# A change to a kernel

A Trainium2 kernel in Tile. Each change is traced through the code before it is run; then its result is given, and at the end why.

## The inputs

From the reference program:

~~~python
D_MODEL = 1024
BATCH = 1
SEQ = 1024
DEPTH = 1
DEC_BATCH = 8
DEC_SEQ = 16
PAST_LEN = 256
CHUNK = 64
EPS = 1e-6
CONV_W = 4
A_WIDTH = D_MODEL // 4
B_WIDTH = D_MODEL // 2
C_WIDTH = D_MODEL - A_WIDTH - B_WIDTH
A_HEADS = 4
A_HEAD_DIM = A_WIDTH // A_HEADS
LRU_C = 8.0
B_HEAD_DIM = 64
B_HEADS = B_WIDTH // B_HEAD_DIM
B_GROUPS = 2
B_HPG = B_HEADS // B_GROUPS
B_STATE = 128
B_CONV_DIM = B_WIDTH + 2 * B_GROUPS * B_STATE
C_HEADS = 4
C_KDIM = C_WIDTH // C_HEADS
C_VDIM = C_WIDTH // C_HEADS
D_FF = ((-(-8 * D_MODEL // 3)) + 255) // 256 * 256
SPLIT_SIZES = (A_WIDTH, A_WIDTH, B_WIDTH, B_CONV_DIM, B_HEADS, C_WIDTH, C_WIDTH, C_WIDTH, C_WIDTH)
SPLIT_IDX = tuple(int(v) for v in np.cumsum(SPLIT_SIZES)[:-1])
IN_COLS = sum(SPLIT_SIZES)
kernel_name = "hymba_rglru_ssd_hgrn2_stream_step"
~~~

The reference program's inputs, by name, type and shape:

~~~text
x_prompt: float32 [1, 1024, 1024]
x_sample: float32 [8, 16, 1024]
state_rglru_conv: float32 [1, 8, 3, 256]
state_rglru_h: float32 [1, 8, 256]
state_ssd_conv: float32 [1, 8, 3, 1024]
state_ssd: float32 [1, 8, 8, 64, 128]
state_hgrn: float32 [1, 8, 4, 64, 64]
norm1_w: float32 [1, 1024]
w_in: float32 [1, 1024, 3080]
rglru_conv_w: float32 [1, 4, 256]
rglru_conv_b: float32 [1, 256]
rglru_wa: float32 [1, 4, 64, 64]
rglru_ba: float32 [1, 256]
rglru_wx: float32 [1, 4, 64, 64]
rglru_bx: float32 [1, 256]
rglru_lambda: float32 [1, 256]
ssd_conv_w: float32 [1, 4, 1024]
ssd_conv_b: float32 [1, 1024]
ssd_dt_bias: float32 [1, 8]
ssd_a_log: float32 [1, 8]
ssd_d: float32 [1, 8]
ssd_norm_w: float32 [1, 512]
hgrn_lb: float32 [1, 256]
hgrn_norm_w: float32 [1, 256]
w_out: float32 [1, 1024, 1024]
norm2_w: float32 [1, 1024]
w_ffn_gate: float32 [1, 1024, 2816]
w_ffn_up: float32 [1, 1024, 2816]
w_ffn_down: float32 [1, 2816, 1024]
final_norm_w: float32 [1024]
~~~

## The kernel

This version passes the check below. Parts that the changes do not touch are left out, as marked.

~~~python
from contextlib import ExitStack
import numpy as np
import concourse.bass as bass
import concourse.tile as tile
from concourse import mybir
from concourse import bacc as _bacc
from concourse._compat import with_exitstack
from concourse.bass_utils import run_bass_kernel_spmd
F32 = mybir.dt.float32
F32R = mybir.dt.float32r
BF16 = mybir.dt.bfloat16
U8 = mybir.dt.uint8
AF = mybir.ActivationFunctionType
ALU = mybir.AluOpType
P = 128
D = 1024
KD = 8
NCHUNK = 3
TPC = 3
CH = TPC * P
NT = NCHUNK * TPC
NTOK = NT * P
NB = 8
DS = 16
DFF = 2816
NF = DFF // P
EPS = 1e-6
NLEV = 7
CORR = [1.0, 1.0 / 3, 1.0 / 5, 1.0 / 7, 1.0 / 9, 1.0 / 11, 1.0 / 13, 1.0 / 15]
V_N1, V_N2, V_CWA, V_CBA, V_BA, V_BX, V_LAM, V_CWB, V_CBB, V_FN = 0, 8, 16, 24, 26, 28, 30, 32, 64, 72
NV = 80
M_UP, M_US, M_BONE, M_SEQ, M_HS, M_RS = 0, 128, 256, 384, 392, 394
NM = 522
POS = [3, 0, 1, 2, 4, 5, 6, 7, 8]
TCARGS = dict(schedule_with_timeline_sim=True)
MPR = 2000
SB = 6
XB = 2
FM = 3
PB = dict(a=2, b=2, c=3, d=1)
TQ = 1
SQ = 1
PRI = 3000
WV = 4
# ... lines 45 to 61 left out
    return np.concatenate([np.eye(P, dtype=np.float32), np.ones((P, P), np.float32), m], 1), lev
@with_exitstack
def hybrid_step(ctx, tc, xT, xTp, vec, rows, nrow, wch, wtk0, wtk1, wout, wgate, wup, wdown,
# ... lines 65 to 67 left out
    V, S, G, T = nc.vector, nc.scalar, nc.gpsimd, nc.tensor
    dma = nc.sync.dma_start
    cp = ctx.enter_context(tc.tile_pool(name="cp", bufs=1))
    xp = ctx.enter_context(tc.tile_pool(name="xp", bufs=1))
    wp = ctx.enter_context(tc.tile_pool(name="wp", bufs=3))
    io = ctx.enter_context(tc.tile_pool(name="io", bufs=1))
    ps = ctx.enter_context(tc.tile_pool(name="ps", bufs=1, space=bass.MemoryType.PSUM))
    dp = ctx.enter_context(tc.tile_pool(name="dp", bufs=1, space=bass.MemoryType.DRAM))
    ffd = dp.tile([NF // 2, P, 7 * NTOK // 2], F32, tag="ffd", name="ffd")
    x1d = dp.tile([P, KD, NTOK], F32, tag="x1d", name="x1d")
    xbcd = dp.tile([NT, P, 8 * P], F32, tag="xbcd", name="xbcd")
    zd = dp.tile([NT, P, 512], F32, tag="zd", name="zd")
    vod = dp.tile([NT, P, 512], F32, tag="vod", name="vod")
    qkbd = dp.tile([NT, P, 6 * P], F32, tag="qkbd", name="qkbd")
    mixd = dp.tile([NCHUNK, P, 2, KD, CH], F32, tag="mixd", name="mixd")
    ad = dp.tile([72, P], F32, tag="acd", name="acd")
    p1 = tc.tile_pool(name="p1", bufs=1)
    cio = cp.tile([P, 2 * P], F32, name="cio")
    vc = cp.tile([P, NV], F32, name="vc")
    cst = cp.tile([P, 4], F32, name="cst")
# ... lines 88 to 90 left out
    ident, ones = cio[:, 0:P], cio[:, P:2 * P]
# ... lines 92 to 94 left out
    rstd1 = cp.tile([P, NT], F32, name="rstd1")
    rrow = cp.tile([P, NTOK], F32, name="rrow")
    def bank(tag, name, shape):
        n = int(np.prod(shape))
        t = ps.tile([P, 512], F32, tag=tag, name=name, bufs=PB[tag])
        v = t[:, 0:n]
        if len(shape) == 2:
            v = v.rearrange("p (a b) -> p a b", b=shape[1])
        elif len(shape) == 3:
            v = v.rearrange("p (a b c) -> p a b c", b=shape[1], c=shape[2])
        return v
    def mm(out, lhsT, rhs, start=True, stop=True):
        T.matmul(out, lhsT, rhs, start=start, stop=stop)
    def mm3(out, a, b, start, stop):
        (ah, al), (bh, bl) = a, b
        T.matmul(out, ah, bh, start=start, stop=False)
        T.matmul(out, ah, bl, start=False, stop=False)
        T.matmul(out, al, bh, start=False, stop=stop)
    def feed():
        return tc.high_priority(offset=PRI)
    wcount, pcount, bcount = [0], [0, 0], [0]
    def load_w(src, n, name, spare=False):
        raw = wp.tile([P, 1056], F32, tag="wraw", name=f"wr_{name}", bufs=2)
        if spare:
            hi, lo = [pg.tile([P, 1024], F32R, tag=t, name=f"wx_{t}") for t in ("s1p", "g1")]
        else:
            hi = wp.tile([P, 1056], F32R, tag="whi", name=f"wh_{name}")
            lo = wp.tile([P, 1056], F32R, tag="wlo", name=f"wl_{name}")
# ... lines 123 to 129 left out
    def wk(w, k, n):
        return w[0][:, k * n:(k + 1) * n], w[1][:, k * n:(k + 1) * n]
    def powc(out, x, c):
        n = x.shape[1]
        G.tensor_tensor(out, x, cst[:, c:c + 1].to_broadcast([P, n]), ALU.pow)
    def rstd_from(out, ss, n):
        V.tensor_scalar(out, ss, 1.0 / n, EPS, ALU.mult, ALU.add)
        powc(out, out, 0)
    def split(dst_hi, dst_lo, src, eng):
        S.activation(dst_hi, src, AF.Copy)
        eng.tensor_tensor(dst_lo, src, dst_hi.bitcast(F32), ALU.subtract)
    pr = p1.__enter__()
    cm = pr.tile([P, NM], F32, name="cm")
    lev = pr.tile([P, NLEV, 64], U8, name="lev")
    rw = pr.tile([P, 24], F32, name="rw")
    nwr = pr.tile([P, 768], F32, name="nwr")
    wbd = pr.tile([P, 4, P], F32, name="wbd")
# ... lines 147 to 149 left out
    st = {}
    def load_cm():
        if "cm" not in st:
            st["cm"] = dma(cio, cmat[:, 0:2 * P])
    def row_scale(rs, sq, c, name):
        load_cm()
        pc = bank("d", f"pss{name}", [TPC])
# ... lines 157 to 160 left out
        dg = io.tile([P, CH], F32, tag="tq", name=f"dg{name}", bufs=TQ)
        for i in range(TPC):
            V.tensor_scalar(dg[:, i * P:(i + 1) * P], ident, rs[:, i:i + 1], None, ALU.mult)
        pb = bank("d", f"prr{name}", [CH])
        mm(pb, ones, dg)
        V.tensor_copy(rrow[:, c * CH:(c + 1) * CH], pb)
    def add_sq(sq, x, k, name, eng):
        if k == 0:
            S.activation(sq, x, AF.Square)
        else:
            tq = io.tile([P, CH], F32, tag="tq", name=f"tq{name}_{k}", bufs=TQ)
            S.activation(tq, x, AF.Square)
            eng.tensor_tensor(sq, sq, tq, ALU.add)
    def slot(c, name, dt=F32R):
        return xp.tile([P, 2, KD, CH], dt, tag=f"hT{c}", name=name)
    def norm1(c):
# ... lines 177 to 179 left out
        for k in range(0, KD, 3):
            n = min(3, KD - k)
            x = pr.tile([P, 3, CH], F32, tag="S", name=f"xk{c}_{k}", bufs=SB)
# ... lines 183 to 195 left out
    def ch_tile(m, name):
        w = st.pop(("w", name), None) or load_w(wch[m], 1024, name)
        for c in range(NCHUNK):
            hT = st["hT", c]
            tg = "a"
            if name[0] in "fq":
                tg = "aabbccc"[pcount[0] % 7]
                pcount[0] += 1
            pm = bank(tg, f"pm{name}_{c}", [CH])
            for k in range(KD):
                mm3(pm, wk(w, k, P), (hT[:, 0, k, :], hT[:, 1, k, :]), k == 0, k == KD - 1)
            yield c, pm
    def tok_piece(w, n, name, ts=range(NT)):
        for t in ts:
            hT, i = st["hT", t // TPC], t % TPC
            pm = bank("a", f"pt{name}_{t}", [n])
            for k in range(KD):
                mm3(pm, (hT[:, 0, k, i * P:(i + 1) * P], hT[:, 1, k, i * P:(i + 1) * P]),
                    wk(w[k // 4], k % 4, n), k == 0, k == KD - 1)
            yield t, pm
    def stile(name, dt=F32):
        return pr.tile([P, NTOK], dt, tag="S", name=name, bufs=SB)
    def plain_tile(m, name):
        out = stile(name)
        for c, pm in ch_tile(m, name):
            cs = slice(c * CH, (c + 1) * CH)
            with feed():
                V.tensor_tensor(out[:, cs], pm, rrow[:, cs], ALU.mult)
        return out
    def conv_tile(m, q, cw, cb, name):
        out = stile(name)
        raw = pr.tile([P, NB * 19 + 3 + 1024], F32, tag="raw", name=f"raw{name}")
        rs = raw[:, 0:NB * 19].rearrange("p (b s) -> p b s", s=19)
# ... lines 229 to 231 left out
        for c, pm in ch_tile(m, name):
# ... lines 233 to 249 left out
    def mix_a(j):
# ... lines 251 to 261 left out
        S.activation(t4, t1, AF.Exp, bias=sp2[:, 2 + j:3 + j], scale=sp2[:, 2 + j:3 + j])
        S.activation(t1, t1, AF.Tanh, bias=sp2[:, j:j + 1], scale=sp2[:, j:j + 1])
# ... lines 264 to 271 left out
        sm = pr.tile([P, NB], F32, tag="sm", name=f"sm{j}")
# ... lines 273 to 285 left out
        S.activation(t4, t4, AF.Tanh, scale=float(np.sqrt(2.0 / np.pi)))
# ... lines 287 to 293 left out
    def to_tiles(dst, src):
        dma(dst.rearrange("t p s -> p t s"), src.rearrange("p (t s) -> p t s", s=P))
# ... lines 296 to 298 left out
        S.activation(ct, f, AF.Tanh, scale=0.5)
        S.activation(ct, ct, AF.Abs)
        S.activation(ct, ct, AF.Ln, bias=cst[:, 1:2], scale=0.5)
# ... lines 302 to 309 left out
    def proj_q(j):
        q = plain_tile(12 + j, f"q{j}")
        S.activation(q, q, AF.Silu)
        to_tiles(qkbd[:, :, j * P:(j + 1) * P], q)
    def proj_vdt():
        w = [load_w(wtk0[h], 1056, f"t0{h}") for h in range(2)]
        for t, pm in tok_piece(w, 264, "v"):
            r = rstd1[:, t:t + 1]
            sg = pr.tile([P, 256], F32, tag="stg", name=f"vs{t}", bufs=2)
            with feed():
                V.scalar_tensor_tensor(dtr[:, t * 8:t * 8 + 8], pm[:, 0:8], r, dtb, ALU.mult, ALU.add)
                S.activation(sg, pm[:, 8:264], AF.Copy, scale=r)
                dma(vod[t, :, 0:256], sg)
    def proj_gate(w, name, dst, ts=range(NT)):
        for t, pm in tok_piece(w, 256, name, ts):
            sg = pr.tile([P, 256], F32, tag="stg", name=f"gs{name}{t}", bufs=2)
            th = pr.tile([P, 256], F32, tag="th", name=f"th{name}{t}", bufs=2)
            with feed():
                S.activation(sg, pm, AF.Copy, scale=rstd1[:, t:t + 1])
                S.activation(th, sg, AF.Tanh, scale=0.5)
                V.scalar_tensor_tensor(sg, th, 1.0, sg, ALU.add, ALU.mult)
                dma(dst[t], sg)
    def proj_og():
        w = [load_w(wtk1[2, h], 1024, f"t3{h}") for h in range(2)]
        proj_gate(w, "og", vod[:, :, 256:512])
    def proj_z():
        for c in range(NCHUNK):
            for g in range(2):
                w = [load_w(wtk1[g, h], 1024, f"t1{g}{h}{c}") for h in range(2)]
                proj_gate(w, f"z{g}", zd[:, :, g * 256:g * 256 + 256], range(c * TPC, (c + 1) * TPC))
    def proj_xbc():
        for m in range(8):
            x = conv_tile(4 + m, 2 + m, [vc[:, V_CWB + j * 8 + m:V_CWB + j * 8 + m + 1] for j in range(4)],
                          vc[:, V_CBB + m:V_CBB + m + 1], f"b{m}")
            with feed():
                S.activation(x, x, AF.Silu)
            to_tiles(xbcd[:, :, m * P:(m + 1) * P], x)
    def halves(ap, m):
        v = ap.rearrange("p j (b two m) -> p (j b) two m", two=2, m=m)
        return v[:, :, 0, :], v[:, :, 1, :]
    def mix_c(t):
        samp, first = t == 0, t == 1
        qkb = pr.tile([P, 6, P], F32, tag="ld1", name=f"qkb{t}", bufs=2)
        dma(qkb.rearrange("p a s -> p (a s)"), qkbd[t])
        vo = pr.tile([P, 512], F32, tag="ld2", name=f"vo{t}", bufs=2)
# ... lines 355 to 359 left out
        for lg in range(l0, NLEV, 2):
            ls = range(lg, min(lg + 2, NLEV))
            W = pr.tile([P, 2, 2, P], F32, tag="W", name=f"W{t}_{lg}", bufs=2)
# ... lines 363 to 370 left out
            Q = qbd[(lg // 2) % 2]
# ... lines 372 to 387 left out
        qe = pr.tile([P, 2, P], F32, tag="qe", name=f"qe{t}")
        ke = pr.tile([P, 2, P], F32, tag="ke", name=f"ke{t}")
# ... lines 390 to 393 left out
        d0 = pr.tile([P, 4], F32, tag="d0", name=f"d0{t}")
# ... lines 395 to 397 left out
        ebl = pr.tile([P, 2, nb], F32, tag="ebl", name=f"ebl{t}")
        bv = bt.rearrange("p j (b s) -> p (j b) s", s=w)
# ... lines 400 to 405 left out
        qx = pr.tile([P, 2, P], F32, tag="qx", name=f"qx{t}")
# ... lines 407 to 411 left out
        kt = pr.tile([P, 256], F32, tag="kt", name=f"kt{t}")
        S.activation(kt, pk.rearrange("p a b -> p (a b)"), AF.Copy)
        po = [bank("c", f"po{t}_{r}", [2, 64]) for r in range(2)]
        if samp:
            sc0 = pr.tile([P, 2, NB, 64], F32, tag="S", name="sc0", bufs=SB)
# ... lines 417 to 430 left out
        if samp:
            V.tensor_tensor(sc0.rearrange("p j b v -> p (j b) v"), sc0.rearrange("p j b v -> p (j b) v"),
                            ebl.rearrange("p j b -> p (j b)").unsqueeze(2).to_broadcast([P, 16, 64]), ALU.mult)
            for j in range(2):
                pn = bank("c", f"pnc{j}", [NB, 64])
                for hh in range(2):
                    h = 2 * j + hh
                    for b in range(0, NB, 4):
                        vm = pr.tile([P, 4, 64], F32, tag="th", name=f"vm{h}{b}", bufs=2)
# ... lines 440 to 455 left out
        o = pr.tile([P, 4, 64], F32, tag="oc", name=f"oc{t}")
# ... lines 457 to 461 left out
        ss = pr.tile([P, 1], F32, tag="ssc", name=f"ssc{t}", bufs=2)
# ... lines 463 to 466 left out
        pm = bank("d", f"pmc{t}", [2, P])
        for j in range(2):
            T.transpose(pm[:, j, :], of[:, j * P:(j + 1) * P], ident)
        mo = pr.tile([P, 2, 2, P], F32R, tag="mo", name=f"mo{t}")
# ... lines 471 to 491 left out
    NH = 8 * NT
    def ssd_steps():
# ... lines 494 to 497 left out
        pb = bank("d", "pacs", [2, NH])
# ... lines 499 to 509 left out
        at = pr.tile([NH, P], F32, tag="sm2", name="acT")
        V.tensor_copy(at, pt[0:NH, :])
        dma(ad, at)
        dab = pr.tile([P, NB, 8], F32, tag="oc", name="dab")
# ... lines 514 to 518 left out
    def mix_b(t, last):
        samp, first = t == 0, t == 1
# ... lines 521 to 523 left out
        cs = slice(i * P, (i + 1) * P)
        bcount[0] += 1
        if bcount[0] % 2:
            wk6 = [pr.tile([P, 1024], F32, tag="S", name=f"wb{t}_{j}", bufs=SB) for j in range(6)]
# ... lines 528 to 534 left out
        for g in range(2):
            L = wk6[2][:, g * 512:g * 512 + 512].rearrange("p (h s) -> p h s", s=P)
# ... lines 537 to 554 left out
        for g in range(2):
            L = Lg[g]
# ... lines 557 to 566 left out
        if samp:
            for b in range(NB):
# ... lines 569 to 575 left out
                bm = pr.tile([P, 2, P], F32, tag="ke", name=f"bm{b}")
# ... lines 577 to 596 left out
        py = bank("c", f"py{t}", [8, 64])
        for h in range(8):
            mm(py[:, h, :], Lg[h // 4][:, h % 4, :], xd[:, h, :])
        if not first:
            for g in range(2):
                V.tensor_tensor(xq[:, g * 4:g * 4 + 4, :], pis[g].rearrange("p (h d) -> p h d", d=64),
                                ex[:, t * 8 + g * 4:t * 8 + g * 4 + 4].unsqueeze(2).to_broadcast([P, 4, 64]),
                                ALU.mult)
            G.tensor_tensor(yv, yv, xq, ALU.add)
# ... lines 606 to 608 left out
        ss = pr.tile([P, 2], F32, tag="ssb", name=f"ssb{t}", bufs=2)
        jk = xq.rearrange("p h d -> p (h d)")
        for g in range(2):
            S.activation(jk[:, g * 256:g * 256 + 256], yf[:, g * 256:g * 256 + 256], AF.Square,
                         accum_out=ss[:, g:g + 1])
        rstd_from(ss, ss, 256)
        for g in range(2):
            V.scalar_tensor_tensor(yf[:, g * 256:g * 256 + 256], yf[:, g * 256:g * 256 + 256], ss[:, g:g + 1],
                                   nwr[:, g * 256:g * 256 + 256], ALU.mult, ALU.mult)
        pm = bank("d", f"pmb{t}", [4, P])
        for k in range(4):
            T.transpose(pm[:, k, :], yf[:, k * P:(k + 1) * P], ident)
        if last:
            mT = st["mT", c]
            split(mT[:, 0, 2:6, cs], mT[:, 1, 2:6, cs], pm, V)
        else:
            mo = wk6[5].bitcast(F32R).rearrange("p (a k s) -> p a k s", a=2, s=P)
            split(mo[:, 0], mo[:, 1], pm, V)
            for hl in range(2):
                dma(mixd[c, :, hl, 2:6, cs], mo[:, hl].bitcast(F32))
        if t == NT - 1:
            dma(o_psb, Sb)
    def mixt(c):
        mT = slot(2 - c, f"mT{c}")
        st["mT", c] = mT
        for hl in range(2):
            for ks in ((0, 2), (6, 8)):
                G.dma_start(mT[:, hl, ks[0]:ks[1], :], mixd[c, :, hl, ks[0]:ks[1], :])
        for hl in range(2):
            G.dma_start(mT[:, hl, 2:6, 0:2 * P], mixd[c, :, hl, 2:6, 0:2 * P])
    def w_out(c):
        mT = st["mT", c]
        cs = slice(c * CH, (c + 1) * CH)
        sq = io.tile([P, CH], F32, tag="sq", name=f"sq2{c}", bufs=SQ)
        for m in range(KD):
            if m % 3 == 0:
                xg = io.tile([P, 1280], F32, tag="xTin", name=f"xr{c}_{m}", bufs=XB)
                n = min(3, KD - m)
                dma(xg[:, 0:n * CH], xTp[c, :, m * CH:(m + n) * CH])
            xr = xg[:, m % 3 * CH:(m % 3 + 1) * CH]
            w = load_w(wout[m], 1024, f"o{m}{c}")
            pm = bank("a", f"pw{c}_{m}", [CH])
            for k in range(KD):
                mm3(pm, wk(w, k, P), (mT[:, 0, k, :], mT[:, 1, k, :]), k == 0, k == KD - 1)
            with feed():
                V.tensor_tensor(xr, xr, pm, ALU.add)
                dma(x1d[:, m, cs], xr)
                add_sq(sq, xr, m, f"2{c}", V)
        r = io.tile([P, TPC], F32, tag="r2", name=f"r2_{c}", bufs=2)
        row_scale(r, [sq], c, f"2{c}")
    with feed():
        dma(vc, vec)
        st["w", "f0"] = load_w(wch[14], 1024, "f0")
        norm1(0)
    dma(cm, cmat[:, 2 * P:])
    levf = pr.tile([P, NLEV, 64], F32, tag="raw", name="levf")
    dma(levf, clev)
    V.tensor_copy(lev, levf)
    dma(rw, rows.to_broadcast([P, 24]))
    dma(nwr, nrow.to_broadcast([P, 768]))
    G.memset(wbd, 0.0)
    for hh in range(2):
        dma(wbd[hh * 64:hh * 64 + 64, :, hh * 64:hh * 64 + 64], wabd[hh * 64:hh * 64 + 64])
    cvs = pr.tile([P, 10, NB, 3], F32, name="cvs")
    dma(cvs[:, 0:2], sca)
    dma(cvs[:, 2:10], scb)
    cvp = pr.tile([P, 10, 3], F32, name="cvp")
    h0t = pr.tile([P, 2, NB], F32, name="h0t")
    dma(h0t, h0)
    hca = pr.tile([P, 2], F32, name="hca")
    hb = cp.tile([P, 4], F32, name="hb")
    V.tensor_scalar(hb, vc[:, V_BA:V_BA + 4], 0.5, None, ALU.mult)
    spt = pr.tile([P, 4 * NH], F32, name="spt")
    nl = cp.tile([P, 4], F32, name="nl")
    V.tensor_scalar(nl[:, 0:2], vc[:, V_LAM:V_LAM + 2], -1.0, None, ALU.mult)
    softplus(nl[:, 2:4], nl[:, 0:2], spt, 2)
    sp2 = cp.tile([P, 4], F32, name="sp2")
    V.tensor_scalar(sp2[:, 0:2], nl[:, 2:4], 2.0, None, ALU.mult)
    V.tensor_scalar(sp2[:, 2:4], nl[:, 2:4], -4.0, None, ALU.mult)
    arow = cp.tile([P, 8], F32, name="arow")
    G.tensor_tensor(arow, cst[:, 2:3].to_broadcast([P, 8]), rw[:, 8:16], ALU.pow)
    V.tensor_scalar(arow, arow, -1.0, None, ALU.mult)
    Sb = pr.tile([P, 512], F32, name="Sb")
    Sc = pr.tile([P, 2, 64], F32, name="Sc")
    att_c = [pr.tile([P, 4, P], F32, name=f"attc{j}") for j in range(2)]
    for a in att_c:
        G.memset(a, 0.0)
    qbd = [pr.tile([P, 2, 2, 2, 64], F32, name=f"qbd{j}") for j in range(2)]
    for a in qbd:
        G.memset(a, 0.0)
    zw = [pr.tile([P, 2, 240], F32, name=f"zw{j}") for j in range(2)]
    for a in zw:
        G.memset(a, 0.0)
    dtr = pr.tile([P, NH], F32, name="dtr")
    sml = pr.tile([P, 6, NH], F32, name="sml")
    etb = pr.tile([P, NB, 8], F32, name="etb")
    with feed():
        norm1(1)
        norm1(2)
# ... lines 708 to 726 left out
    st["ws"] = xp.tile([P, 6, 1024], F32, tag="hT0", name="ws")
    st["s0f"] = xp.tile([P, NB, 512], F32, tag="hT1", name="s0f")
    dma(st["s0f"], s0b)
    for c in range(NCHUNK):
        ts = [POS.index(c * TPC + i) for i in range(TPC)]
        for t in ts:
            if t == ts[-1]:
                mixt(c)
            with tc.high_priority(offset=MPR):
                mix_b(t, t == ts[-1])
        if c == 1:
# ... lines 738 to 740 left out
    pg = ctx.enter_context(tc.tile_pool(name="p2", bufs=1))
    BN, BO = (256, 320), (0, 512)
    B0 = [pg.tile([P, 2, 7, 256], F32R, tag=f"b0_{k}", name=f"b0_{k}") for k in range(4)]
    B1 = []
    B11, B21, B22, T1, T4, T2, T3 = range(7)
    def b_part(s, k, hl, lo, n):
        if s == 0:
            return B0[k][:, hl, lo:lo + n, :]
        u = k * 2 + hl
        if lo < 3:
            t, o = (0, u * 3) if u < 5 else (1, 0) if u == 5 else (2, (u - 6) * 3)
        else:
            t, o = (0, 15) if u == 0 else (1, 3 + (u - 1) * 4) if u < 5 else (2, 6 + (u - 5) * 4)
        o += lo - (3 if lo >= 3 else 0)
        return B1[t][:, o * 320:(o + n) * 320].rearrange("p (j s) -> p j s", s=320)
    def build(s):
        n, o = BN[s], BO[s]
        if s == 0:
            x0 = xp.tile([P, 4, 4, 256], F32, tag="hT2", name="x0")
        else:
            B1.extend(xp.tile([P, 19 * 320], F32R, tag=f"hT{j}", name=f"b1_{j}") for j in range(3))
        for k in range(4):
            if s == 0:
                t = x0[:, k]
            else:
                t = (pg if k % 3 == 0 else io).tile([P, 1280], F32, tag=("xb", "xTin", "xTin")[k % 3], name=f"xb{k}",
                                                    bufs=(1, XB, XB)[k % 3])
                t = t.rearrange("p (j s) -> p j s", s=n)
            for j, kk, h in ((0, k, 0), (1, k + 4, 0), (2, k + 4, 1), (3, k, 1)):
                dma(t[:, j, :], x1d[:, kk, o + h * n:o + h * n + n])
                V.scalar_tensor_tensor(t[:, j, :], t[:, j, :], n2[:, kk:kk + 1], rrow[:, o + h * n:o + h * n + n],
                                       ALU.mult, ALU.mult)
            split(b_part(s, k, 0, 0, 3), b_part(s, k, 1, 0, 3), t[:, 0:3, :], V if s else G)
            for d, x, z in ((0, 3, 0), (3, 2, 3), (2, 2, 0), (1, 1, 2)):
                V.tensor_tensor(t[:, d, :], t[:, x, :], t[:, z, :], ALU.subtract)
            split(b_part(s, k, 0, 3, 4), b_part(s, k, 1, 3, 4), t, V)
    def a_parts(w, pair, name, single):
        def pairs(src, nm, eng=G):
            hi = wp.tile([P, 1056], F32R, tag="whi", name=f"ah_{nm}")[:, 0:1024]
            lo = wp.tile([P, 1056], F32R, tag="wlo", name=f"al_{nm}")[:, 0:1024]
            split(hi, lo, src, eng)
            return hi, lo
        with feed():
            ra, rb = [wp.tile([P, 1056], F32, tag="wraw", name=f"wr_{name}{j}", bufs=2)[:, 0:1024] for j in range(2)]
            for j, r in enumerate((ra, rb)):
                dma(r, w[2 * pair + j])
            s1 = pg.tile([P, 512], F32, tag="s1", name=f"s1_{name}")
            s1p = pg.tile([P, 2, 512], F32R, tag="s1p", name=f"s1p_{name}")
            g0 = pairs(ra, f"{name}0")
            V.tensor_tensor(s1, rb[:, 0:512], rb[:, 512:1024], ALU.add)
            V.tensor_tensor(rb[:, 0:512], ra[:, 0:512], rb[:, 0:512], ALU.subtract)
            V.tensor_tensor(ra[:, 0:512], s1, ra[:, 0:512], ALU.subtract)
            V.tensor_tensor(ra[:, 512:1024], ra[:, 512:1024], ra[:, 0:512], ALU.subtract)
            g2 = pairs(ra, f"{name}2")
            g1 = pairs(rb, f"{name}1", V if single else G)
            split(s1p[:, 0, :], s1p[:, 1, :], s1, V)
        def half(g, j):
            return g[0][:, j * 512:j * 512 + 512], g[1][:, j * 512:j * 512 + 512]
        return dict(A11=half(g0, 0), A12=half(g0, 1), S1=(s1p[:, 0, :], s1p[:, 1, :]), S3=half(g1, 0),
                    A22=half(g1, 1), S2=half(g2, 0), S4=half(g2, 1))
    def gate_up(pair, ss, tag):
        gt = {s: pg.tile([P, 2, 2, BN[s]], F32, tag=f"g{s}", name=f"g{s}_{tag}") for s in ss}
        for w, up in ((wgate, False), (wup, True)):
            nm = f"{'gu'[up]}{tag}"
            tm = {}
            for s in ss:
                tm[s] = [pg.tile([P, BN[s]], F32, tag=f"pt{s}{j}", name=f"pt{s}{j}_{nm}") for j in range(3)]
            A = a_parts(w, pair, nm, len(ss) == 1)
            def prod(a, b, s):
                pm = bank("abcabcdc"[pcount[0] % 8], f"p{a}{s}_{nm}", [BN[s]])
                pcount[0] += 1
                for k in range(4):
                    ks = slice(k * P, (k + 1) * P)
                    mm3(pm, (A[a][0][:, ks], A[a][1][:, ks]),
                        (b_part(s, k, 0, b, 1)[:, 0, :], b_part(s, k, 1, b, 1)[:, 0, :]), k == 0, k == 3)
                return pm
            def out(s, i, h, x, pm):
                g, u = gt[s][:, i, h, :], tm[s][0]
                if up:
                    V.tensor_tensor(u, x, pm, ALU.add)
                    G.tensor_tensor(g, g, u, ALU.mult)
                else:
                    V.tensor_tensor(g, x, pm, ALU.add)
                    S.activation(g, g, AF.Silu)
            for sp in ((1,), (0,)) if up and pair == NF // 2 - 1 else (ss,):
                for s in sp:
                    S.activation(tm[s][0], prod("A11", B11, s), AF.Copy)
                for s in sp:
                    V.tensor_tensor(tm[s][1], tm[s][0], prod("S2", T2, s), ALU.add)
                for s in sp:
                    out(s, 0, 0, tm[s][0], prod("A12", B21, s))
                for s in sp:
                    V.tensor_tensor(tm[s][2], tm[s][1], prod("S3", T3, s), ALU.add)
                for s in sp:
                    pm = prod("S1", T1, s)
                    V.tensor_tensor(tm[s][1], tm[s][1], pm, ALU.add)
                    out(s, 1, 1, tm[s][2], pm)
                for s in sp:
                    out(s, 1, 0, tm[s][2], prod("A22", T4, s))
                for s in sp:
                    out(s, 0, 1, tm[s][1], prod("S4", B22, s))
        for s in ss:
            n, o = BN[s], 7 * BO[s] // 2
            b11, b12, b21, b22 = [gt[s][:, i, h, :] for i in range(2) for h in range(2)]
            t1, t2, t3 = tm[s]
            V.tensor_tensor(t1, b12, b11, ALU.subtract)
            V.tensor_tensor(t3, b22, b12, ALU.subtract)
            V.tensor_tensor(t2, b22, t1, ALU.subtract)
            V.tensor_tensor(b12, b21, t2, ALU.subtract)
            dma(ffd[pair, :, o:o + 4 * n], gt[s].rearrange("p i h s -> p (i h s)"))
            for j in range(3):
                dma(ffd[pair, :, o + (4 + j) * n:o + (5 + j) * n], tm[s][j])
    w_out(2)
    build(0)
    gate_up(0, (0,), "0a")
    build(1)
    gate_up(0, (1,), "0b")
    for pair in range(1, NF // 2):
        gate_up(pair, (0, 1), str(pair))
    E = [xp.tile([P, 6144], F32R, tag=f"hT{j}", name=f"e{j}") for j in range(3)]
    AS = [pg.tile([P, 3584], F32R, tag=f"b0_{k}", name=f"as{k}") for k in range(4)]
    GRP = [(0,)] + [(f, f + 1) for f in range(1, NF // 2, 2)]
    D11, DT4, D21, D22, DT1, DT2, DT3 = range(7)
    A11, A12, A22, S2, S4, S1, S3 = range(7)
    def a_view(g, mp):
        nf = len(GRP[g])
        if g == 0:
            v = (E[2][:, 3584:5376], AS[3][:, 0:1792], AS[3][:, 1792:3584], AS[2][:, 0:1792])[mp]
        else:
            v = AS[mp]
        return v.rearrange("p (a f o s) -> p a f o s", a=2, f=nf, s=P)
    def b_part2(s, j, q, m):
        n = BN[s]
        if s == 1 or j == 0:
            v = E[j if s else 2][:, 0:14 * n].rearrange("p (a o s) -> p a o s", a=2, s=n)
            return v[:, 0, q:q + m], [(q, v[:, 1, q:q + m])]
        hi = E[2][:, 3584:5376].rearrange("p (o s) -> p o s", s=n)
        l0 = E[1][:, 4480:6016].rearrange("p (o s) -> p o s", s=n)
        l1 = E[2][:, 5376:5632].rearrange("p (o s) -> p o s", s=n)
        e = min(q + m, 6)
        return hi[:, q:q + m], ([(q, l0[:, q:e])] if q < 6 else []) + ([(6, l1)] if q + m == 7 else [])
    def stage(n, name):
        k = pcount[1] % 4
        pcount[1] += 1
        if k == 3 and n <= NTOK:
            return rrow[:, 0:n]
        if k == 1:
            return pg.tile([P, 1280], F32, tag="xb", name=name)[:, 0:n]
        return io.tile([P, 1280], F32, tag="xTin", name=name, bufs=XB)[:, 0:n]
    def prep_b(g, s):
        n, o = BN[s], 7 * BO[s] // 2
        with feed():
            for j, f in enumerate(GRP[g]):
                for q, m in ((0, 4), (4, 3)):
                    t = stage(m * n, f"fr{g}{s}{j}{q}")
                    dma(t, ffd[f, :, o + q * n:o + (q + m) * n])
                    t = t.rearrange("p (o s) -> p o s", s=n)
                    hi, ls = b_part2(s, j, q, m)
                    S.activation(hi, t, AF.Copy)
                    for q2, lo in ls:
                        m2 = lo.shape[1]
                        (G if q else V).tensor_tensor(
                            lo, t[:, q2 - q:q2 - q + m2], hi[:, q2 - q:q2 - q + m2].bitcast(F32), ALU.subtract)
    def prep_a(g, mp):
        fs = GRP[g]
        t = stage(512 * len(fs), f"wd{g}_{mp}")
        v = a_view(g, mp)
        with feed():
            dma(t, wdown[mp, :, fs[0] * 512:(fs[0] + len(fs)) * 512])
            t = t.rearrange("p (f q s) -> p f q s", q=4, s=P)
            split(v[:, 0, :, 0:3], v[:, 1, :, 0:3], t[:, :, 0:3], V)
            V.tensor_tensor(t[:, :, 2], t[:, :, 3], t[:, :, 2], ALU.add)
            V.tensor_tensor(t[:, :, 3], t[:, :, 0], t[:, :, 3], ALU.subtract)
            V.tensor_tensor(t[:, :, 0], t[:, :, 2], t[:, :, 0], ALU.subtract)
            V.tensor_tensor(t[:, :, 1], t[:, :, 1], t[:, :, 0], ALU.subtract)
            split(v[:, 0, :, 3:7], v[:, 1, :, 3:7], t, G)
    acc = {}
    def acc_slots():
        u = {0: [], 1: []}
        for tag, n in (("whi", 3), ("wlo", 3), ("wraw", 2)):
            for j in range(n):
                t = wp.tile([P, 1056], F32, tag=tag, name=f"ac_{tag}{j}", **(dict(bufs=2) if tag == "wraw" else {}))
                u[1] += [t[:, i * 320:(i + 1) * 320] for i in range(3)]
        for tag, w, n in (("s1", 512, 2), ("s1p", 1024, 4), ("g0", 1024, 4), ("g1", 1280, 5),
                          ("pt00", 256, 1), ("pt01", 256, 1), ("pt02", 256, 1), ("pt10", 320, 1), ("pt11", 320, 1),
                          ("pt12", 320, 1), ("tq", CH, 1), ("sq", CH, 1), ("ac", 256, 1)):
            t = (io if tag in ("tq", "sq") else pg).tile([P, w], F32, tag=tag, name=f"ac_{tag}")
            u[0] += [t[:, i * 256:(i + 1) * 256] for i in range(n)]
        for s in range(2):
            for mp in range(4):
                for a in range(6):
                    acc[s, mp, a] = u[s][mp * 6 + a]
    C11, U2, W7, Y5, C12, C21 = range(6)
    def products(g, s, mp):
        nf = len(GRP[g])
        first, final = g == 0, g == len(GRP) - 1
        av = a_view(g, mp)
        bv = []
        for j in range(nf):
            bv.append([(x[:, 0], ls[0][1][:, 0]) for x, ls in (b_part2(s, j, b, 1) for b in range(7))])
        c11, u2, w7, y5, c12, c21 = [acc[s, mp, a] for a in range(6)]
        def prod(a, b):
            pm = bank("abcabcdc"[pcount[0] % 8], f"pd{g}_{s}{mp}{a}", [BN[s]])
            pcount[0] += 1
            for j in range(nf):
                mm3(pm, (av[:, 0, j, a], av[:, 1, j, a]), bv[j][b], j == 0, j == nf - 1)
            return pm
        def add(x, pm, new=None):
            with feed():
                if first and new is not None:
                    if new is S:
                        S.activation(x, pm, AF.Copy)
                    else:
                        V.tensor_copy(x, pm)
                else:
                    V.tensor_tensor(x, x, pm, ALU.add)
        pm = prod(A11, D11)
        add(c11, pm, S)
        add(u2, pm, V)
        add(u2, prod(S2, DT2))
        add(w7, prod(S3, DT3), S)
        if final:
            with feed():
                V.tensor_tensor(w7, w7, u2, ALU.add)
                G.tensor_tensor(c21, c21, w7, ALU.add)
        add(y5, prod(S1, DT1), S)
        if final:
            with feed():
                V.tensor_tensor(w7, w7, y5, ALU.add)
                V.tensor_tensor(y5, y5, u2, ALU.add)
                V.tensor_tensor(c12, c12, y5, ALU.add)
        add(c12, prod(S4, D22), V)
        add(c21, prod(A22, DT4), V)
        add(c11, prod(A12, D21))
    def residual(s, mp):
        n = BN[s]
        xr = stage(4 * n, f"xr3{s}{mp}")
        dma(xr.rearrange("p (i s) -> p i s", i=2), x1d[:, 2 * mp:2 * mp + 2, BO[s]:BO[s] + 2 * n])
        x11, x12, x21, x22 = [xr[:, i * n:(i + 1) * n] for i in range(4)]
        G.tensor_tensor(x21, x21, x22, ALU.subtract)
        for a, x in ((C11, x11), (C12, x12), (C21, x21), (W7, x22)):
            G.tensor_tensor(acc[s, mp, a], acc[s, mp, a], x, ALU.add)
    def final_out(s, mp, i, h):
        return acc[s, mp, ((C11, C12), (C21, W7))[i][h]]
    def squares(s, mp):
        n = BN[s]
        if mp == 0:
            st["sq"] = pg.tile([P, 1280], F32, tag="xb", name=f"t3{s}")
        with feed():
            for h in (1, 0):
                for i in range(2):
                    x = final_out(s, mp, i, h)
                    sq = acc[s, 0, (U2, Y5)[h]]
                    if mp == 0 and i == 0:
                        S.activation(sq, x, AF.Square)
                    else:
                        k = h * 2 + i
                        t = st["sq"][:, k * n:(k + 1) * n]
                        S.activation(t, x, AF.Square)
                        (V if (s == 0 and mp == 3 and h == 0) else G).tensor_tensor(sq, sq, t, ALU.add)
                    S.activation(x, x, AF.Copy, scale=fn[:, 2 * mp + i:2 * mp + i + 1])
    def stats(s, h):
        n = BN[s]
        sq = acc[s, 0, (U2, Y5)[h]]
        parts = [(o, min(P, n - o)) for o in range(0, n, P)]
        pc = bank("d", f"pf{s}{h}", [len(parts)])
        rs = io.tile([P, len(parts)], F32, tag="r2", name=f"r3{s}{h}", bufs=2)
        dg = io.tile([P, 1280], F32, tag="xTin", name=f"dg{s}{h}", bufs=XB)[:, 0:n]
        for i, (o, w) in enumerate(parts):
            mm(pc[0:w, i:i + 1], sq[:, o:o + w], ones[:, 0:1])
        for w, a, b in ((P, 0, n // P),) + (((64, n // P, n // P + 1),) if n % P else ()):
            V.tensor_scalar(rs[0:w, a:b], pc[0:w, a:b], 1.0 / D, EPS, ALU.mult, ALU.add)
            G.tensor_tensor(rs[0:w, a:b], rs[0:w, a:b], cst[0:w, 0:1].to_broadcast([w, b - a]), ALU.pow)
        for i, (o, w) in enumerate(parts):
            V.tensor_scalar(dg[0:w, o:o + w], ident[0:w, 0:w], rs[0:w, i:i + 1], None, ALU.mult)
        pb = bank("d", f"pr{s}{h}", [n])
        for i, (o, w) in enumerate(parts):
            mm(pb[:, o:o + w], ones[0:w, :], dg[0:w, o:o + w])
        cs = slice(BO[s] + h * n, BO[s] + h * n + n)
        V.tensor_copy(rrow[:, cs], pb)
    def scale_out(s, h):
        n = BN[s]
        cs = slice(BO[s] + h * n, BO[s] + h * n + n)
        for m in range(KD):
            x = final_out(s, m // 2, m % 2, h)
            (G if m % 3 == 1 or s and m % 2 else V).tensor_tensor(x, x, rrow[:, cs], ALU.mult)
            dma(y[:, m, cs], x)
    prep_b(0, 1)
    for mp in range(4):
        prep_a(0, mp)
    acc_slots()
    prep_b(0, 0)
    for g in range(len(GRP)):
        final = g == len(GRP) - 1
        for s in (1, 0):
            for mp in range(4):
                products(g, s, mp)
                if final:
                    squares(s, mp)
                    if s == 0 and mp < 3:
                        for f in (lambda: (stats(1, 1), stats(1, 0)), lambda: scale_out(1, 1), lambda: scale_out(1, 0))[mp:mp + 1]:
                            f()
                elif s == 0:
                    for q in ((0, 1, (), (2, 3)) if g == 0 else range(4))[mp:mp + 1]:
                        for x in np.atleast_1d(q):
                            prep_a(g + 1, int(x))
            if 0 < g < len(GRP) - 1:
                residual(s, g - 1)
            if not final:
                prep_b(g + 1, s)
    for h in (1, 0):
        with feed():
            stats(0, h)
            scale_out(0, h)
def _lay(i):
    a = {k: np.ascontiguousarray(np.asarray(v)) for k, v in i.items()}
    cc = np.concatenate
    def vecs(*xs):
        return cc([np.asarray(x).reshape(-1, P) for x in xs], 0).T
    xs = a["x_sample"].reshape(1, P, D)
    xtok = cc([xs, a["x_prompt"].reshape(8, P, D)], 0)
    xT, xTp = [v.reshape(NCHUNK, CH, KD, P).transpose(0, 3, 2, 1).reshape(NCHUNK, P, KD * CH)
               for v in (xtok, xtok[np.argsort(POS)])]
    w = a["w_in"][0]
    def cht(w, c0, n):
        return w[:, c0:c0 + n].reshape(KD, P, n // P, P).transpose(2, 1, 0, 3).reshape(n // P, P, KD * P)
    def tok(w):
        n = w.shape[1]
        return w.reshape(2, 4, P, n).transpose(0, 2, 1, 3).reshape(2, P, 4 * n)
    wch = cc([cht(w, 0, 512), cht(w, 1024, 1024), cht(w, 2056, 512)], 0)
    wtk0 = tok(cc([w[:, 2048:2056], w[:, 2568:2824]], 1))
    wtk1 = np.stack([tok(w[:, 512:768]), tok(w[:, 768:1024]), tok(w[:, 2824:3080])])
    wo = a["w_out"][0]
    wout = cht(wo, 0, D)
    vec = vecs(a["norm1_w"], a["norm2_w"], a["rglru_conv_w"], a["rglru_conv_b"], a["rglru_ba"], a["rglru_bx"],
               a["rglru_lambda"], a["ssd_conv_w"], a["ssd_conv_b"], a["final_norm_w"])
    rows = cc([a["ssd_dt_bias"], a["ssd_a_log"], a["ssd_d"]], 1)
    nrow = cc([a["ssd_norm_w"], a["hgrn_norm_w"]], 1)
    wabd = np.stack([a["rglru_wa"][0].reshape(2, P, 64), a["rglru_wx"][0].reshape(2, P, 64)])
    wabd = wabd.reshape(4, P, 64).transpose(1, 0, 2)
    sca = a["state_rglru_conv"][0].reshape(NB, 3, 2, P).transpose(3, 2, 0, 1)
    scb = a["state_ssd_conv"][0].reshape(NB, 3, 8, P).transpose(3, 2, 0, 1)
    h0 = a["state_rglru_h"][0].reshape(NB, 2, P).transpose(2, 1, 0)
    s0b = a["state_ssd"][0].reshape(NB, 512, P).transpose(2, 0, 1)
    s0c = a["state_hgrn"][0].reshape(NB, 2, P, 64).transpose(2, 1, 0, 3)
    wd = a["w_ffn_down"][0].reshape(NF // 2, 2, P, 4, 2, P).transpose(3, 2, 0, 4, 1, 5)
    wd = wd.reshape(4, P, NF // 2, 4, P)[:, :, :, [0, 1, 3, 2]].reshape(4, P, NF // 2 * 512)
    cmat, clev = _consts()
    return [xT, xTp, vec, rows, nrow, wch, wtk0, wtk1, wout,
            cht(a["w_ffn_gate"][0], 0, DFF), cht(a["w_ffn_up"][0], 0, DFF), wd,
            wabd, sca, scb, h0, s0b, s0c, cmat, clev]
_OUTS = [(P, KD, NTOK), (P, 2, 3), (P, 2), (P, 8, 3), (P, 512), (P, 2, 64),
         (P, 2, NB, 3), (P, 2, NB), (P, 8, NB, 3), (P, NB, 512), (P, 2, NB, 64)]
def _unlay(o):
    yy, pca, ph, pcb, psb, psc, sca, sh, scb, ssb, ssc = o
    yy = yy.transpose(2, 1, 0).reshape(NT, P, D)[POS].reshape(NTOK, D)
    return (yy[P:].reshape(1, 1024, D), yy[:P].reshape(NB, DS, D),
            pca.transpose(2, 1, 0).reshape(1, 1, 3, 256), ph.T.reshape(1, 1, 256),
            pcb.transpose(2, 1, 0).reshape(1, 1, 3, 1024), psb.T.reshape(1, 1, 8, 64, 128),
            psc.transpose(1, 0, 2).reshape(1, 1, 4, 64, 64),
            sca.transpose(2, 3, 1, 0).reshape(1, NB, 3, 256), sh.transpose(2, 1, 0).reshape(1, NB, 256),
            scb.transpose(2, 3, 1, 0).reshape(1, NB, 3, 1024),
            ssb.transpose(1, 2, 0).reshape(1, NB, 8, 64, 128),
            ssc.transpose(2, 1, 0, 3).reshape(1, NB, 4, 64, 64))
def kernel(**inputs):
    arrays = [np.ascontiguousarray(x) for x in _lay(inputs)]
    nc = _bacc.Bacc("TRN2", target_bir_lowering=False, num_devices=1)
    feed, aps = {}, []
    for j, x in enumerate(arrays):
        name = f"in_{j}_dram"
        feed[name] = x
        aps.append(nc.dram_tensor(name, x.shape, mybir.dt.from_np(x.dtype), kind="ExternalInput").ap())
    outs = []
    for j, s in enumerate(_OUTS):
        outs.append(nc.dram_tensor(f"out_{j}_dram", s, F32, kind="ExternalOutput").ap())
    with tile.TileContext(nc, **TCARGS) as tc:
        hybrid_step(tc, *aps, *outs)
    r = run_bass_kernel_spmd(nc, [feed], core_ids=[0]).results[0]
    return tuple(np.ascontiguousarray(v) for v in _unlay([np.asarray(r[f"out_{j}_dram"]) for j in range(len(_OUTS))]))
~~~

## The check

Each version is built for the chip and then run in the instruction-level simulator with its race detector on. The run must end, and the outputs must be finite and agree with the reference within bounds. A version can fail by a data race, a semaphore race, a deadlock, NaN or inf, wrong values, a read of memory that it has not written, or a refusal by the build. The simulator fills memory that was never written with NaN and refuses most reads of bytes that still belong to an earlier tile. Tile gives a tile its slot at its first write; tiles of one tag take their slots in the order in which the code first writes them, while other ready work may be reordered; a deadlock over slots is found when the kernel is built.

## Change 1, to the kernel above

~~~diff
--- before.py
+++ after.py
@@ -841,6 +841,9 @@
                     out(s, 0, 1, tm[s][1], prod("S4", B22, s))
         for s in ss:
             n, o = BN[s], 7 * BO[s] // 2
+            if pair == 0:
+                dma(ffd[pair, :, o:o + 4 * n], gt[s].rearrange("p i h s -> p (i h s)"))
+                continue
             b11, b12, b21, b22 = [gt[s][:, i, h, :] for i in range(2) for h in range(2)]
             t1, t2, t3 = tm[s]
             V.tensor_tensor(t1, b12, b11, ALU.subtract)
@@ -859,16 +862,11 @@
         gate_up(pair, (0, 1), str(pair))
     E = [xp.tile([P, 6144], F32R, tag=f"hT{j}", name=f"e{j}") for j in range(3)]
     AS = [pg.tile([P, 3584], F32R, tag=f"b0_{k}", name=f"as{k}") for k in range(4)]
-    GRP = [(0,)] + [(f, f + 1) for f in range(1, NF // 2, 2)]
+    NG = NF // 4 + 1
     D11, DT4, D21, D22, DT1, DT2, DT3 = range(7)
     A11, A12, A22, S2, S4, S1, S3 = range(7)
-    def a_view(g, mp):
-        nf = len(GRP[g])
-        if g == 0:
-            v = (E[2][:, 3584:5376], AS[3][:, 0:1792], AS[3][:, 1792:3584], AS[2][:, 0:1792])[mp]
-        else:
-            v = AS[mp]
-        return v.rearrange("p (a f o s) -> p a f o s", a=2, f=nf, s=P)
+    def a_view(mp):
+        return AS[mp].rearrange("p (a f o s) -> p a f o s", a=2, f=2, s=P)
     def b_part2(s, j, q, m):
         n = BN[s]
         if s == 1 or j == 0:
@@ -890,7 +888,7 @@
     def prep_b(g, s):
         n, o = BN[s], 7 * BO[s] // 2
         with feed():
-            for j, f in enumerate(GRP[g]):
+            for j, f in enumerate((2 * g - 1, 2 * g)):
                 for q, m in ((0, 4), (4, 3)):
                     t = stage(m * n, f"fr{g}{s}{j}{q}")
                     dma(t, ffd[f, :, o + q * n:o + (q + m) * n])
@@ -902,11 +900,10 @@
                         (G if q else V).tensor_tensor(
                             lo, t[:, q2 - q:q2 - q + m2], hi[:, q2 - q:q2 - q + m2].bitcast(F32), ALU.subtract)
     def prep_a(g, mp):
-        fs = GRP[g]
-        t = stage(512 * len(fs), f"wd{g}_{mp}")
-        v = a_view(g, mp)
+        t = stage(1024, f"wd{g}_{mp}")
+        v = a_view(mp)
         with feed():
-            dma(t, wdown[mp, :, fs[0] * 512:(fs[0] + len(fs)) * 512])
+            dma(t, wdown[mp, :, (2 * g - 1) * 512:(2 * g + 1) * 512])
             t = t.rearrange("p (f q s) -> p f q s", q=4, s=P)
             split(v[:, 0, :, 0:3], v[:, 1, :, 0:3], t[:, :, 0:3], V)
             V.tensor_tensor(t[:, :, 2], t[:, :, 3], t[:, :, 2], ALU.add)
@@ -931,19 +928,50 @@
                 for a in range(6):
                     acc[s, mp, a] = u[s][mp * 6 + a]
     C11, U2, W7, Y5, C12, C21 = range(6)
+    A0 = E[2][:, 2048:6144].rearrange("p (m a q s) -> p m a q s", m=4, a=2, s=P)
+    def b0_view(s):
+        n = BN[s]
+        return E[2 if s == 0 else 0][:, 0:8 * n].rearrange("p (a q s) -> p a q s", a=2, s=n)
+    def prep0_b(s):
+        n, o = BN[s], 7 * BO[s] // 2
+        v = b0_view(s)
+        with feed():
+            t = stage(4 * n, f"fr0{s}")
+            dma(t, ffd[0, :, o:o + 4 * n])
+            split(v[:, 0], v[:, 1], t.rearrange("p (q s) -> p q s", s=n), V)
+    def prep0_a(j):
+        with feed():
+            t = stage(1024, f"wd0_{j}")
+            for i in range(2):
+                dma(t[:, i * 512:(i + 1) * 512], wdown[2 * j + i, :, 0:512])
+            v = A0[:, 2 * j:2 * j + 2]
+            split(v[:, :, 0], v[:, :, 1], t.rearrange("p (m q s) -> p m q s", m=2, s=P), (V, G)[j])
+    def products0(s, mp):
+        bv = b0_view(s)
+        for i, h, a in ((0, 0, C11), (1, 1, W7), (0, 1, C12), (1, 0, C21)):
+            pm = bank("abcabcdc"[pcount[0] % 8], f"pd0_{s}{mp}{a}", [BN[s]])
+            pcount[0] += 1
+            for k in range(2):
+                q = ((0, 1), (3, 2))[i][k]
+                mm3(pm, (A0[:, mp, 0, q], A0[:, mp, 1, q]), (bv[:, 0, 2 * k + h], bv[:, 1, 2 * k + h]), k == 0, k == 1)
+            x = acc[s, mp, a]
+            with feed():
+                if a == C21:
+                    V.tensor_tensor(x, pm, acc[s, mp, W7], ALU.subtract)
+                else:
+                    S.activation(x, pm, AF.Copy)
     def products(g, s, mp):
-        nf = len(GRP[g])
-        first, final = g == 0, g == len(GRP) - 1
-        av = a_view(g, mp)
+        first, final = g == 1, g == NG - 1
+        av = a_view(mp)
         bv = []
-        for j in range(nf):
+        for j in range(2):
             bv.append([(x[:, 0], ls[0][1][:, 0]) for x, ls in (b_part2(s, j, b, 1) for b in range(7))])
         c11, u2, w7, y5, c12, c21 = [acc[s, mp, a] for a in range(6)]
         def prod(a, b):
             pm = bank("abcabcdc"[pcount[0] % 8], f"pd{g}_{s}{mp}{a}", [BN[s]])
             pcount[0] += 1
-            for j in range(nf):
-                mm3(pm, (av[:, 0, j, a], av[:, 1, j, a]), bv[j][b], j == 0, j == nf - 1)
+            for j in range(2):
+                mm3(pm, (av[:, 0, j, a], av[:, 1, j, a]), bv[j][b], j == 0, j == 1)
             return pm
         def add(x, pm, new=None):
             with feed():
@@ -955,10 +983,10 @@
                 else:
                     V.tensor_tensor(x, x, pm, ALU.add)
         pm = prod(A11, D11)
-        add(c11, pm, S)
+        add(c11, pm)
         add(u2, pm, V)
         add(u2, prod(S2, DT2))
-        add(w7, prod(S3, DT3), S)
+        add(w7, prod(S3, DT3))
         if final:
             with feed():
                 V.tensor_tensor(w7, w7, u2, ALU.add)
@@ -969,8 +997,8 @@
                 V.tensor_tensor(w7, w7, y5, ALU.add)
                 V.tensor_tensor(y5, y5, u2, ALU.add)
                 V.tensor_tensor(c12, c12, y5, ALU.add)
-        add(c12, prod(S4, D22), V)
-        add(c21, prod(A22, DT4), V)
+        add(c12, prod(S4, D22))
+        add(c21, prod(A22, DT4))
         add(c11, prod(A12, D21))
     def residual(s, mp):
         n = BN[s]
@@ -991,33 +1019,41 @@
                 for i in range(2):
                     x = final_out(s, mp, i, h)
                     sq = acc[s, 0, (U2, Y5)[h]]
-                    if mp == 0 and i == 0:
-                        S.activation(sq, x, AF.Square)
-                    else:
-                        k = h * 2 + i
-                        t = st["sq"][:, k * n:(k + 1) * n]
-                        S.activation(t, x, AF.Square)
-                        (V if (s == 0 and mp == 3 and h == 0) else G).tensor_tensor(sq, sq, t, ALU.add)
+                    k = h * 2 + i
+                    t = sq if mp == 0 and i == 0 else st["sq"][:, k * n:(k + 1) * n]
+                    S.activation(t, x, AF.Square)
+                    if mp < 3 and (mp or i):
+                        G.tensor_tensor(sq, sq, t, ALU.add)
                     S.activation(x, x, AF.Copy, scale=fn[:, 2 * mp + i:2 * mp + i + 1])
-    def stats(s, h):
+    def stats(s):
         n = BN[s]
-        sq = acc[s, 0, (U2, Y5)[h]]
-        parts = [(o, min(P, n - o)) for o in range(0, n, P)]
-        pc = bank("d", f"pf{s}{h}", [len(parts)])
-        rs = io.tile([P, len(parts)], F32, tag="r2", name=f"r3{s}{h}", bufs=2)
-        dg = io.tile([P, 1280], F32, tag="xTin", name=f"dg{s}{h}", bufs=XB)[:, 0:n]
-        for i, (o, w) in enumerate(parts):
-            mm(pc[0:w, i:i + 1], sq[:, o:o + w], ones[:, 0:1])
-        for w, a, b in ((P, 0, n // P),) + (((64, n // P, n // P + 1),) if n % P else ()):
-            V.tensor_scalar(rs[0:w, a:b], pc[0:w, a:b], 1.0 / D, EPS, ALU.mult, ALU.add)
-            G.tensor_tensor(rs[0:w, a:b], rs[0:w, a:b], cst[0:w, 0:1].to_broadcast([w, b - a]), ALU.pow)
-        for i, (o, w) in enumerate(parts):
+        dg = io.tile([P, 1280], F32, tag="xTin", name=f"dg{s}", bufs=XB)[:, 0:2 * n]
+        parts = [(h, o, min(P, n - o)) for h in range(2) for o in range(0, n, P)]
+        parts = sorted(parts, key=lambda p: -p[2])
+        pc = bank("d", f"pf{s}", [len(parts)])
+        rs = io.tile([P, len(parts)], F32, tag="r2", name=f"r3{s}", bufs=2)
+        for i, (h, o, w) in enumerate(parts):
+            sq = [acc[s, 0, (U2, Y5)[h]]] + [st["sq"][:, k * n:(k + 1) * n] for k in (2 * h, 2 * h + 1)]
+            for j, x in enumerate(sq):
+                mm(pc[0:w, i:i + 1], x[:, o:o + w], ones[:, 0:1], j == 0, j == 2)
+        nf = sum(p[2] == P for p in parts)
+        for w, a, b in ((P, 0, nf), (64, nf, len(parts))):
+            if a < b:
+                V.tensor_scalar(rs[0:w, a:b], pc[0:w, a:b], 1.0 / D, EPS, ALU.mult, ALU.add)
+                G.tensor_tensor(rs[0:w, a:b], rs[0:w, a:b], cst[0:w, 0:1].to_broadcast([w, b - a]), ALU.pow)
+        for i, (h, o, w) in enumerate(parts):
+            o += h * n
             V.tensor_scalar(dg[0:w, o:o + w], ident[0:w, 0:w], rs[0:w, i:i + 1], None, ALU.mult)
-        pb = bank("d", f"pr{s}{h}", [n])
-        for i, (o, w) in enumerate(parts):
-            mm(pb[:, o:o + w], ones[0:w, :], dg[0:w, o:o + w])
-        cs = slice(BO[s] + h * n, BO[s] + h * n + n)
-        V.tensor_copy(rrow[:, cs], pb)
+        for h in range(2):
+            pb = bank("d", f"pr{s}{h}", [n])
+            for i, (hh, o, w) in enumerate(parts):
+                if hh == h:
+                    mm(pb[:, o:o + w], ones[0:w, :], dg[0:w, h * n + o:h * n + o + w])
+            cs = slice(BO[s] + h * n, BO[s] + h * n + n)
+            if h:
+                S.activation(rrow[:, cs], pb, AF.Copy)
+            else:
+                V.tensor_copy(rrow[:, cs], pb)
     def scale_out(s, h):
         n = BN[s]
         cs = slice(BO[s] + h * n, BO[s] + h * n + n)
@@ -1025,33 +1061,38 @@
             x = final_out(s, m // 2, m % 2, h)
             (G if m % 3 == 1 or s and m % 2 else V).tensor_tensor(x, x, rrow[:, cs], ALU.mult)
             dma(y[:, m, cs], x)
-    prep_b(0, 1)
-    for mp in range(4):
-        prep_a(0, mp)
+    prep0_b(1)
+    for j in range(2):
+        prep0_a(j)
     acc_slots()
-    prep_b(0, 0)
-    for g in range(len(GRP)):
-        final = g == len(GRP) - 1
+    prep0_b(0)
+    for g in range(NG):
+        final = g == NG - 1
         for s in (1, 0):
             for mp in range(4):
+                if g == 0:
+                    products0(s, mp)
+                    if s == 1:
+                        prep_a(1, mp)
+                    continue
                 products(g, s, mp)
                 if final:
+                    if s == 0 and mp == 0:
+                        with feed():
+                            stats(1)
                     squares(s, mp)
-                    if s == 0 and mp < 3:
-                        for f in (lambda: (stats(1, 1), stats(1, 0)), lambda: scale_out(1, 1), lambda: scale_out(1, 0))[mp:mp + 1]:
-                            f()
+                    if s == 0 and 0 < mp < 3:
+                        scale_out(1, 2 - mp)
                 elif s == 0:
-                    for q in ((0, 1, (), (2, 3)) if g == 0 else range(4))[mp:mp + 1]:
-                        for x in np.atleast_1d(q):
-                            prep_a(g + 1, int(x))
-            if 0 < g < len(GRP) - 1:
+                    prep_a(g + 1, mp)
+            if 0 < g < NG - 1:
                 residual(s, g - 1)
             if not final:
                 prep_b(g + 1, s)
-    for h in (1, 0):
-        with feed():
-            stats(0, h)
-            scale_out(0, h)
+    with feed():
+        stats(0)
+        scale_out(0, 1)
+        scale_out(0, 0)
 def _lay(i):
     a = {k: np.ascontiguousarray(np.asarray(v)) for k, v in i.items()}
     cc = np.concatenate
~~~

### Trace

1. The diff, hunk by hunk.
 - `gate_up`: for `pair == 0`, only `gt[s]` goes to `ffd[0, :, o:o+4n]`, then `continue`.
 - `GRP` becomes `NG`; `a_view(mp)` always returns `AS[mp]` (tags `b0_k`) with f=2.
 - `prep_b` and `prep_a` use pairs `2g-1, 2g` and columns `(2g-1)*512:(2g+1)*512`.
 - New `A0` (E[2] words 2048:6144), `b0_view`, `prep0_b`, `prep0_a`, `products0`: tags hT0 and hT2, staging slots, PSUM tags a to d, `acc`.
 - `products`: `first` is g==1; C11, W7, C12 and C21 now always add.
 - `squares`: the mp=3 squares stay in `st["sq"]` (tag xb).
 - `stats(s)`: both halves in one `pc` (tag d), three matmuls per column, `dg` of 2n words, `rs` up to 6 columns, a ScalarE copy to `rrow` for h=1.
 - The driver loop and the tail are reordered.

2. Group coverage. NF=22, so `NG = 22//4+1 = 6`. Groups 1..5 take pairs (1,2), (3,4), (5,6), (7,8), (9,10), and group 0 takes pair 0, which makes 11 pairs. For g=1, `wdown` columns are 512:1536; for g=5 they are 4608:5632, the end of the 11*512 columns. `residual(s, g-1)` runs for g=1..4, giving mp 0..3. The coverage is complete.

3. Does pair 0's DRAM data have the layout that the reader assumes? `gt[s]` is [P, i, h, n], written as `p (i h s)`, so q = 2i+h. Here i is the f tile, which is the contraction index of the down product. `prep0_b` reads `ffd[0, :, o:o+4n]`, and `products0` takes `bv[:, 0, 2*k+h]`, the same order. For s=1, o=1792 and 4n=1280, up to 3072; for s=0 it is 0:1024. The dropped words, n slots 4..6, are read only by `prep_b`, whose smallest f is now 1. Nothing reads unwritten DRAM. The skipped subtractions overwrote `b12` in place, so the plain blocks now survive until the DMA.

4. Weight indices. `_lay` gives (mp, p, pair, i*2+k, s) permuted by [0,1,3,2]: position 0=(0,0), 1=(0,1), 2=(1,1), 3=(1,0). `q = ((0, 1), (3, 2))[i][k]` picks (0,0),(0,1) for i=0 and (1,0),(1,1) for i=1. The product is C[i,h] = sum over k of A[i,k]B[k,h], in mm3 form with start at k=0 and stop at k=1. That is the plain block product.

5. Are the seeds consistent with the later recombination? In the final group the outputs are C22 = w7+u2+y5, C21 = c21+w7+u2, C12 = c12+y5+u2 and C11 = c11. A plain contribution must therefore put C22 into w7, C12 into c12, C11 into c11 and C21−C22 into c21. The tuple `(0,0,C11),(1,1,W7),(0,1,C12),(1,0,C21)` does this, the last by `V.tensor_tensor(x, pm, acc[s, mp, W7], ALU.subtract)`, with W7 written two turns earlier. `residual` uses the same rule with x21−x22. At g=1, `add(c11, pm)`, `add(w7, ...)`, `add(c12, ...)` and `add(c21, ...)` add to seeded data, while `add(u2, pm, V)` and `add(y5, ..., S)` copy, since those two were not seeded. No accumulator is read unwritten.

6. SBUF views. `A0` is 4096 words = 4*2*4*128. `b0_view(0)` is E[2][0:2048], which ends where A0 starts. `b0_view(1)` is E[0][0:2560]. In `prep0_a(j)`, `v[:, :, 0]` is [P,2,4,128], matching `t` as (m q s); its two DMAs fill words 0:512 and 512:1024 with mp 2j and 2j+1. Three free dimensions fit the 3-D patterns of a two-tensor op, and `prep_a` already has that rank. `AS[mp]` is 3584 = 2*2*7*128.

7. Can `prep_b(1, s)` overwrite group 0 operands too early? For g=0, s=1 the code issues `products0(1, 0..3)` with `prep_a(1, 0..3)`, then `prep_b(1, 1)`, which writes E[0][0:4480] and E[1][0:4480]. Neither touches A0 or `b0_view(0)`. Then come `products0(0, 0..3)` and `prep_b(1, 0)`, which writes E[2][0:5632] and E[1][4480:6016]. All E[2] readers precede it in code, and Tile tracks write-after-read on each tile. `prep_a(1, mp)` writes AS, which group 0 never reads; its tag `b0_k` waits only for the last B0 reads in pair 10.

8. Slot order of the accumulators. For s=1, whi0 holds indices 0..2, whi1 3..5, whi2 6..8. First writes are C11 at 0 (whi0), C12 at 4 (whi1), C11 at 6 (whi2), then C12 at 10 in wlo0. Later tiles follow in list order, and each tag has as many buffers as accumulator tiles. The old occupants are `a_parts` tiles with no later reader. For s=0 the tags each hold one tile. No cycle forms.

9. Staging. `stage` calls: fr01 k=0 (xTin, 1280), wd0_0 k=1 (xb), wd0_1 k=2 (xTin), fr00 k=3 with n=1024 ≤ 1152, so `rrow[:, 0:1024]`. The last scale read of rrow is in `build(1)`, earlier in code. A later 1280-word request at k=3 fails `n <= NTOK` and takes xTin. Each staged tile is consumed before any further stage call depends on it.

10. `squares`. For mp=0, i=0, `t = sq`; the other five squares of mp 0..2 are added by GpSimd under `mp < 3 and (mp or i)`. For mp=3 the two squares stay at k=2h and 2h+1. `stats` sums `sq` and exactly these two slices, 8 squares per half. 4*320=1280 fits the xb tile. `sq` aliases U2 and Y5 of mp 0, whose last recombination reads are in `products(5, s, 0)`, just before.

11. Is `st["sq"]` still the s=1 tile when `stats(1)` reads it? At g=5, s=0, mp=0 the code runs products, `stats(1)`, then `squares(0, 0)`, which rebinds it. Tag xb has one buffer, and t3 for s=0 is first written after the s=1 readers in code. No stage call occurs in group 5. No deadlock arises here.

12. `stats(1)` by hand. The sorted parts are (0,0,128), (0,128,128), (1,0,128), (1,128,128), (0,256,64), (1,256,64); nf=4. `rs[0:128, 0:4]` and `rs[0:64, 4:6]` match the written parts of `pc`, and reads of the last two columns are limited to w=64. `dg` slices for h=1 start at 320, 448, 576 and end at 640; `pb` reads the same ones, since the earlier `o +=` only rebinds. For s=0, nf=4 of 4, so `a < b` skips the 64-row case. `rs` of 24 bytes stays in the 32-byte padding that 12 bytes took.

13. Accumulation in one bank: columns of `pc` form successive groups of three in bank d. The Trainium skill's PSUM page states that a `first_mm` clears the written bits of the whole bank for its quadrants. Could column 1's start fall between column 0's j=1 and j=2, whose `st["sq"]` operand comes late? In program order column 0 stops before column 1 starts, and two TensorE instructions on one bank of a tile keep queue order under Tile. MATMULs complete in program order as well. The data of a finished column survives the clear, which touches bits only. This rests on that queue-order statement.

14. Bank d has one buffer: `pc`, then `pb` h=0, then `pb` h=1, each first written after the previous one's readers in code. Products share tag d and wait the same way; `pc` depends only on s=1 squares already issued. The h=1 copy by ScalarE writes rrow[832:1152], disjoint from VectorE's 512:832. `scale_out(1, 2-mp)` for mp=1,2 gives halves 1 and 0, after `stats(1)`.

15. Legality. `products0` has one PSUM input and one SBUF input on VectorE; `prep0_a(1)` runs GpSimd on SBUF only; F32R destinations are produced by the same `split`. Outputs of 256 or 320 columns fit one bank.

16. Weighing. No fault was found. The riskiest new access is the three-matmul group per column in the shared bank of `stats`, closed by the program order of `mm(..., j == 0, j == 2)` with queue order within a bank. Next is the c21 seed, closed by the `ALU.subtract` against W7. The forecast is a pass.

Verdict before the run: it passes the check (chance of passing: 90 in 100).

### Result

The version passed the check.

## Why change 1 passed

A near version failed with a data race:

~~~text
RaceCondition: Single-core race (core 0)
READ(t30_14521) without proper synchronization with prior op WRITE(t31_14230) which is Activation instruction #769, but this READ is only synchronized with Activation instructions through #763.
Prior Instruction I-14455 : ACT Activation wait:S[DVE_49]>=1955 out=[dt.float32@t31_14230_set:[[1280, 128], [1, 320]]] in=[dt.float32@ac_wraw0_11662_set:[[1056, 128], [1, 320]], 0, 1, 0] func=ActivationFunctionType.Square  update:S[Activation_49]++1
[cut]
~~~

From that version to this one:

~~~diff
--- before.py
+++ after.py
@@ -1078,9 +1078,9 @@
                 products(g, s, mp)
                 if final:
-                    squares(s, mp)
                     if s == 0 and mp == 0:
                         with feed():
                             stats(1)
-                    elif s == 0 and mp < 3:
+                    squares(s, mp)
+                    if s == 0 and 0 < mp < 3:
                         scale_out(1, 2 - mp)
                 elif s == 0:
~~~

The easiest place to break is the rebinding in `squares`: when `mp == 0`, `st["sq"]` becomes a new `xb` tile, `t3{s}`. The new `stats(s)` looks up `st["sq"]` at call time, because the `mp == 3` squares are no longer folded into `sq`. In the last group, with `s == 0` and `mp == 0`, the passing version traces `stats(1)` before `squares(s, mp)`. The lookup therefore still finds `t31`, and Tile makes those matmuls wait for its squares. `t30`, sharing the single `xb` slot, is written only after them.

The near version ran `squares(0, 0)` first. `stats(1)` then took 320-word slices of `t30`, in which `squares(0, 0)` had written only words 256:512 and 768:1024. The message shows this: the READ names `t30`, the unsynchronised WRITE is a 320-wide Square into `t31`. Its input `ac_wraw0` holds C11, U2 and W7 of `mp` 3 for `s` 1, so this is a `squares(1, 3)` result that the statistics needed. Which slice the READ covers is not printed; likely it lies where `t30` had no write to wait for. The rule comes from the code's binding order, and the message confirms it.

The trace in hindsight. The forecast was right. Step 11 decided it: it asked whether `st["sq"]` is still the s=1 tile when `stats(1)` reads it, and closed this on the call order, exactly what the near version reverses. Step 10 supplied the other half, two squares left per half. Step 16 nevertheless ranked the three-matmul groups in `pc` as riskiest, ahead of that rebinding. The pass settles for the checker the doubts on the shared bank, the c21 seed and the E[2] views; it settles nothing about the chip. No deciding step rested on left-out lines.

To carry over. When a change makes a later function read a tile through a mutable entry such as `st["sq"]`, check for every call that the entry has not already been rebound to the next iteration's tile, above all where both names share one slot.
